# A change to a kernel

A Trainium2 kernel in raw Bass. Each change is traced through the code before it is run; then its result is given, and at the end why.

## The inputs

From the reference program:

~~~python
D_MODEL = 1024
BATCH = 1
SEQ = 256
DEPTH = 2
GRID_W = 64
CTX_LEN = 256
N_MOD = 6
EPS = 1e-6
D_CONV = D_MODEL // 2
CONV_WIDTH = 31
D_POOL = D_MODEL // 2
POOL_WINDOWS = (2, 4, 8, 16)
POOL_GROUP = D_POOL // len(POOL_WINDOWS)
EVEN_IN = 2 * D_CONV + D_POOL
EVEN_MIX = D_CONV + D_POOL
MLA_HEADS = 4
Q_LORA = D_MODEL // 4
KV_LORA = D_MODEL // 8
QK_NOPE = 128
QK_ROPE = 64
V_HEAD = 128
DIFF_HEADS = 4
DIFF_QK = 64
DIFF_V = 128
DIFF_QK_COLS = DIFF_HEADS * 2 * DIFF_QK
Q_COLS = Q_LORA + DIFF_QK_COLS
KV_COLS = KV_LORA + QK_ROPE + DIFF_QK_COLS + DIFF_HEADS * DIFF_V
ODD_IN = Q_COLS + KV_COLS
ODD_MIX = MLA_HEADS * V_HEAD + DIFF_HEADS * DIFF_V
MLA_SCALE = (QK_NOPE + QK_ROPE) ** -0.5
DIFF_SCALE = DIFF_QK ** -0.5
ROPE_BASE = 10000.0
Q_BLOCK = 128
N_EXPERTS = 32
N_GROUPS = 8
EXPERTS_PER_GROUP = N_EXPERTS // N_GROUPS
TOP_K = 2
D_EXPERT = 256
N_EVEN = (DEPTH + 1) // 2
N_ODD = DEPTH // 2
kernel_name = "hybrid_conv_pool_mla_diffattn_moe_dit"
~~~

The reference program's inputs, by name, type and shape:

~~~text
x: float32 [1, 256, 1024]
c: float32 [1, 1024]
ctx: float32 [1, 256, 1024]
c_ctx: float32 [1024]
mod_w: float32 [2, 1024, 6144]
mod_b: float32 [2, 6144]
norm_g: float32 [2, 2, 1024]
even_w_in: float32 [1, 1024, 1536]
conv_dw_w: float32 [1, 31, 512]
conv_dw_b: float32 [1, 512]
conv_ln_g: float32 [1, 512]
conv_ln_b: float32 [1, 512]
pool_w: float32 [1, 4, 128, 128]
pool_scale: float32 [1, 512]
even_w_out: float32 [1, 1024, 1024]
odd_w_in: float32 [1, 1024, 1984]
mla_g_cq: float32 [1, 256]
mla_w_uq: float32 [1, 256, 768]
mla_g_ckv: float32 [1, 128]
mla_w_ukv: float32 [1, 128, 1024]
qk_g_mla: float32 [1, 2, 192]
qk_g_diff: float32 [1, 2, 64]
diff_lambda: float32 [1, 4, 64]
diff_sub_g: float32 [1, 128]
odd_w_out: float32 [1, 1024, 1024]
router_w: float32 [1024, 32]
router_b: float32 [32]
moe_w_gate: float32 [2, 32, 1024, 256]
moe_w_up: float32 [2, 32, 1024, 256]
moe_w_down: float32 [2, 32, 256, 1024]
~~~

## The kernel

This version passes the check below. Parts that the changes do not touch are left out, as marked.

~~~python
from contextlib import ExitStack
import math
import numpy as np
import concourse.bass as bass
from concourse import mybir
P = 128
D = 1024
KC = D // P
NT = 4
HALF = 256
TOK = 512
N_MOD = 6
# ... lines 13 to 21 left out
ST = 64
NOROW = 1024
# ... lines 24 to 31 left out
AX = mybir.AxisListType
# ... lines 33 to 126 left out
def generator_kernel(nc, a, out):
    STREAM = stream_plan()
    where = {u: n for n, u in enumerate(STREAM)}
    PLACES = slot_plan(STREAM)
    with ExitStack() as ctx:
# ... lines 132 to 134 left out
        def sem(name):
            if name not in sems:
                sems[name] = ctx.enter_context(nc.semaphore(name))
            return sems[name]
# ... lines 139 to 146 left out
        X = sb("X", [P, NT, D])
        ring = sb("ring", [P, RING, 4096])
        hT = sb("hT", [P, KC, TOK])
        B = sb("B", [P, 4096])
        GB = sb("GB", [P, 2, D])
# ... lines 152 to 154 left out
        WORK = sb("WORK", [P, 8576])
        small = sb("small", [P, 860])
        smalli = sb("smalli", [P, 72], U32)
        bank = [ctx.enter_context(nc.psum_tensor(f"bank{i}", [P, 512], F32)) for i in range(8)]
        h2d = nc.dram_tensor("h2_rows", (TOK, D), F32, kind="Internal").ap()
        xa = nc.dram_tensor("x_old", (TOK, D), F32, kind="Internal").ap()
        xb = nc.dram_tensor("x_new", (TOK, D), F32, kind="Internal").ap()
        HALVES = "t (h c) -> (t h) c"
        def C(name, lo=0, hi=None):
            s, e = CONST[name]
            return cst[:, s + lo:(e if hi is None else s + hi)]
        ident = C("ident")
        used = [0]
        def cut(n):
            used[0] += n
# ... lines 170 to 176 stand in the diff
            if at == WORK_SLOT:
                return WORK[:, 4480:8576]
            if at == X_SLOT:
                return X[:, :, :].rearrange("p i d -> p (i d)")
# ... lines 181 to 186 left out
        def passed(eng):
            eng.sem_inc(sem("passed"), 1)
# ... lines 189 to 207 left out
            return whole(n, a["down_pack"][L, e])
        def routing(L):
            nt, c, over, ntile = moe_plan(L)
# ... lines 211 to 217 stand in the diff
            used[0] = base
            return r
        ITEMS = ([("ckv", t, 0) for t in range(4)] + [("ql", t, 0) for t in (2, 3)]
# ... lines 221 to 225 left out
        wk = WORK
        big = wk[:, 0:1024]
        onehot = wk[:, 1024:1536]
        brhs = wk[:, 1536:1536 + 4 * 110]
# ... lines 230 to 236 left out
        XG = [hw[0:ST, 1024 * i:1024 * i + 1024] for i in (0, 1)]
# ... lines 238 to 261 left out
        def freed(n):
# ... lines 263 to 269 left out
            if u[0] == "oin":
                return "proj_mm", 1 + max(i for i, it in enumerate(ITEMS) if it[0] == u[1])
# ... lines 272 to 367 left out
        def attention_pe(pe):
# ... lines 369 to 401 left out
            def turn_o(i):
# ... lines 403 to 407 left out
                pe.transpose(bank[6][:, 0:P], OR[i % 2], ident).then_inc(sem("o_turned"), 1)
# ... lines 409 to 417 left out
        def attention_scalar(act, mod_copy):
# ... lines 419 to 443 left out
            for i, (kind, t, p) in enumerate(ITEMS):
# ... lines 445 to 452 left out
                if kind == "vd":
                    act.wait_ge(sem("xs"), 12)
# ... lines 455 to 483 left out
            def o_squares(i):
# ... lines 485 to 488 left out
                act.activation(OR[j], bank[5][:, 0:P], ACT.Square, accum_out=oss[:, j:j + 1]).then_inc(sem("o_squares"), 1)
# ... lines 490 to 503 left out
        def moe_scalar(act, L, gate_rows, experts):
            nt, c, over, ntile = moe_plan(L)
# ... lines 506 to 509 left out
            for i in range(2 * nt):
                act.wait_ge(sem("h2_turned"), 8 * L + i + 1)
                act.activation(B[:, 512 * i:512 * i + 512], bank[3 + i % 2][:, :], ACT.Copy).then_inc(sem("h2_rows"), 1)
# ... lines 513 to 521 left out
        def bump(eng, names):
            for name, n in names:
                eng.sem_inc(sem(name), n)
        def overflow_count(eng, L):
            eng.wait_ge(sem("slots_ready"), L + 1)
# ... lines 527 to 541 left out
        def overflow_pe(pe, L):
            n = overflow_count(pe, L)
            with pe.If(n > 0):
                pe.wait_ge(sem("y_used_0"), GROUPS * (L + 1))
                for name in ("over_gu", "over_down"):
                    pe.sem_inc(sem(f"{name}{L}"), 1)
# ... lines 548 to 579 left out
        def overflow_vector(dve, L):
            c = moe_plan(L)[1]
            n = overflow_count(dve, L)
            with dve.If(n > 0):
                steps = (4, 3)[L]
                dve.sem_inc(sem(f"over_he{L}"), 1)
                dve.sem_inc(sem(f"over_rows{L}"), 1)
                with dve.Fori(0, n) as j:
# ... lines 588 to 597 left out
                    if L == 0:
                        gate = YO[0]
                        dve.scalar_tensor_tensor(out=gate, in0=GM[1], scalar=msk[:, bass.ds(j + 8 * c, 1)], in1=GM[0],
                                                 op0=ALU.mult, op1=ALU.add).then_inc(sem(f"over_t1{L}"), 1)
# ... lines 602 to 604 left out
                    dve.tensor_tensor(YO[0], YO[0], XR[0], ALU.add).then_inc(sem(f"over_rows{L}"), 1)
# ... lines 606 to 621 left out
        def overflow_pool(pool, L, n):
            c = moe_plan(L)[1]
            with pool.If(n > 0):
                with pool.Fori(0, n) as j:
                    pool.tensor_copy(smalli[:, 34:35], smalli[:, bass.ds(j + (4 + 8 * c), 1)])
                    pool.tensor_copy(smalli[:, 35:36], smalli[:, bass.ds(j + (48 + 8 * c), 1)]).then_inc(sem(f"over_index{L}"), 1)
# ... lines 628 to 631 left out
                    grp = pool.value_load(smalli[0:1, bass.ds(j + 26, 1)], min_val=0, max_val=GROUPS - 1)
# ... lines 633 to 651 left out
        def nth(tag):
            return ("a0", "m0", "a1", "m1").index(tag)
        def gates_before(tag):
            return {"a0": 0, "m0": 4, "a1": 6, "m1": 8}[tag]
        def x_tiles(tag):
            return (2, 3) if tag == "m1" else (0, 1, 2, 3)
        def norm_of(tag):
            return int(tag[1]), int(tag[0] == "m"), 3 * int(tag[0] == "m")
        def stream_cols(tag):
            return [(1, 0, 256)] if tag == "m1" else [(0, 0, 256), (1, 256, 512)]
        @block.sync
        def _(sp):
            def load(n, pairs):
                at, before, last = PLACES[n]
                if last is not None:
                    s, v = freed(last)
                    if s in ("gu_done", "down_done"):
                        expert_slot_freed(sp, STREAM[last][1], s, v)
                    else:
                        sp.wait_ge(sem(s), v)
                elif at == WORK_SLOT:
                    save_rows(STREAM[n][1])
                elif at == X_SLOT:
                    L = STREAM[n][1]
                    sp.wait_ge(sem("x_saved"), (64, 96)[L])
                    sp.wait_ge(sem("xs"), (8, 14)[L])
# ... lines 678 to 684 stand in the diff
            sp.dma_start(rows[0:96, 0, :], a["mod_b"].rearrange("i (v p) -> (i v) p", p=P)).then_inc(sem("rows_in"), 16)
            sp.dma_start(rows[0:124, 1, :], a["conv_dw_w"][0].rearrange("t (c p) -> (t c) p", p=P)).then_inc(sem("rows_in"), 16)
            for n, u in enumerate(STREAM):
                if n == 1:
                    sp.wait_ge(sem("rows_in"), 16 * 14)
                if n in (3, 4):
                    tokens = a[("ctx", "x")[n - 3]][0].rearrange("(i p) d -> i p d", p=P)
                    for i in range(2):
                        sp.dma_start(X[:, 2 * (n - 3) + i, :], tokens[i]).then_inc(sem("x_in"), 16)
                if u == ('oin', 'ckv'):
                    sp.wait_ge(sem("moe_done"), 1)
                    for t in range(NT):
                        sp.dma_start(X[:, t, :], xb[t * P:(t + 1) * P, :]).then_inc(sem(f"x_back_{t // 2}"), 16)
                load(n, load_sources(u) if u[0] not in ("gu", "down") else expert_sources(u[1], u[2], n, u[0]))
            sp.wait_ge(sem("x_saved"), 96)
        @block.tensor
        def _(pe):
            pe.wait_ge(sem("rows_in"), 16 * 14)
            pe.wait_ge(sem("const_in"), 16)
            pe.transpose(bank[7][:, 0:128], rows[:, 0, :], ident)
            pe.transpose(bank[7][:, 128:252], rows[0:124, 1, :], ident[0:124, 0:124])
            pe.transpose(bank[7][:, 256:294], rows[0:NROWS3, 2, :], ident[0:NROWS3, 0:NROWS3]).then_inc(sem("par_turned"), 1)
# ... lines 707 to 719 left out
            def mod_turn(i):
# ... lines 721 to 723 left out
                for c in range(4):
                    mm = pe.matmul(bank[7][:, 4 * c:4 * c + 4], MR[:, i % 2, c * P:(c + 1) * P], C("sel"), start=True, stop=True)
# ... lines 726 to 729 left out
            def turn_x(tag, tiles):
                for i in range(len(tiles) // 2):
                    pe.wait_ge(sem("xs"), 4 * nth(tag) + 2 * i + 2)
                    for k in range(KC):
                        u = KC * i + k
# ... lines 735 to 741 stand in the diff
                for s in streams:
                    for h in range(2):
                        if n >= 2:
                            pe.wait_ge(sem("gate_rows"), gates_before(tag) + n - 1)
                        for c in range(4):
                            mm = pe.matmul(bank[banks[n % 2]][:, c * P:(c + 1) * P],
                                           mods[:, L, v, 4 * h + c, s:s + 1].to_broadcast([P, P]), ident, start=True, stop=True)
                        mm.then_inc(sem("gate_mms"), 1)
                        n += 1
            def moe_gates(L, banks):
                for n, col in enumerate((mods[:, 0, 5, :, 0:1], gdiff.unsqueeze(2)) if L == 0 else (mods[:, 1, 5, :, 1:2],)):
                    for c in range(4):
                        for h in range(2):
                            k = 4 * h + c
                            mm = pe.matmul(bank[banks[n]][ST * h:ST * h + ST, c * P:(c + 1) * P], col[:, k, :].to_broadcast([P, ST]), ident,
                                           start=True, stop=True)
                    mm.then_inc(sem("gate_mms"), 1)
            def project_out(L, lhs, tiles, first=0, between=None):
                for h in range(2):
# ... lines 761 to 763 left out
                    for j, t in enumerate(tiles):
                        i = h * len(tiles) + j
# ... lines 766 to 772 left out
            def route(L):
                nt, c, over, ntile = moe_plan(L)
                for i in range(2):
                    pe.wait_ge(sem(f"ht_{i}"), 8 * nth(f"m{L}") + (8, 4)[L])
# ... lines 777 to 781 left out
                for t in range(nt):
                    mm = pe.matmul(bank[2][:, t * 32:t * 32 + 32], MR[:, 0, t * P:(t + 1) * P], C("sel32"), start=True, stop=True)
                mm.then_inc(sem("logits"), 1)
                def h_rows(tiles):
                    for t in tiles:
                        for h in range(2):
# ... lines 788 to 790 left out
                            for k in range(4):
                                mm = pe.transpose(bank[3 + i % 2][:, k * P:(k + 1) * P], hT[:, 4 * h + k, t * P:(t + 1) * P], ident)
                            mm.then_inc(sem("h2_turned"), 1)
# ... lines 794 to 805 stand in the diff
                for t in range(nt):
                    mm = pe.matmul(bank[6][:, 0:5 * ntile], onehot[:, t * P:(t + 1) * P],
                                   brhs[:, t * 5 * ntile:(t + 1) * 5 * ntile], start=t == 0, stop=t == nt - 1)
# ... lines 809 to 814 left out
            def experts(L):
                c = moe_plan(L)[1]
                G0, U0 = GROUPS * L, STEPS * L
                def turn_rows(g, s):
# ... lines 819 to 821 left out
                    elif g and c == 2:
                        pe.wait_ge(sem("hg_1"), G0 + g)
                    for k in range(KC):
                        mm = pe.transpose(bank[0][:, k * ST:(k + 1) * ST], XG[s][:, k * P:(k + 1) * P], ident[0:ST, 0:ST])
                    mm.then_inc(sem(f"hg_turned_{s}"), 1)
                def gate_up(u, s, middle=None):
# ... lines 828 to 835 left out
                    elif u:
                        pe.wait_ge(sem("he_1"), U0 + u)
                    dst = bank[7] if s else bank[1 + u % 2]
                    for k in range(KC):
                        if k == KC // 2 and middle:
                            middle()
                        for x in range(2):
                            mm = pe.matmul(dst[ST * x:ST * x + ST, :], HG[s][:, k, :], slot(units[x])[:, k, :], start=k == 0, stop=k == KC - 1)
                    mm.then_inc(sem(f"gu_done_{s}"), 1)
                def turn_hidden(u, s):
                    pe.wait_ge(sem(f"he_{s}"), U0 + u + 1)
                    for f in range(2):
                        mm = pe.transpose(bank[3 + s][:, f * P:(f + 1) * P], HE[s][:, f * P:(f + 1) * P], ident)
                    mm.then_inc(sem(f"he_turned_{s}"), 1)
                def down(u, s):
# ... lines 851 to 857 left out
                    for f in range(2):
                        for x in range(2):
                            for h in range(2):
                                mm = pe.matmul(bank[5 + s][ST * h:ST * h + ST, :], HET[s][:, f, ST * x:ST * x + ST],
# ... lines 862 to 871 left out
                pe.wait_ge(sem("slots_ready"), L + 1)
# ... lines 873 to 957 left out
            for m in range(4):
                if m == 0:
                    pe.wait_ge(sem("ln_rows"), 4)
                for t in range(NT):
                    mm = pe.transpose(bank[m][:, t * P:(t + 1) * P], LNS[:, t, m * P:(m + 1) * P], ident)
# ... lines 963 to 968 left out
            def layer1_mods(i):
                if i == 1:
                    mod_multiply(6)
                elif i == 2:
# ... lines 973 to 979 left out
            pe.wait_ge(sem("gate_rows"), gates_before("a1"))
            turn_x("m0", range(4))
# ... lines 982 to 985 left out
            turn_x("a1", range(4))
# ... lines 987 to 991 left out
            gates("a1", 1, 2, (1,), (4, 5))
# ... lines 993 to 995 left out
            turn_x("m1", (2, 3))
# ... lines 997 to 1000 left out
        def _(act):
# ... lines 1002 to 1007 left out
                act.dma_start(rows[r - 256:r - 256 + n, 2, :], src).then_inc(sem("rows_in"), 16)
            act.wait_ge(sem("par_ready"), 1)
            act.activation(csg[:, :], par[:, R_CCTX:R_CCTX + 16], ACT.Sigmoid).then_inc(sem("cs_sig"), 1)
# ... lines 1011 to 1022 stand in the diff
                act.activation(MR[:, i % 2, :], bank[6][:, :], ACT.Copy).then_inc(sem("mod_rows"), 1)
            def mod_columns(i):
                L, v = MOD_PAIRS[i]
# ... lines 1026 to 1033 left out
            def hcols(tag):
                L, n, v = norm_of(tag)
                act.wait_ge(sem("gsc"), 2 * L + n + 1)
                for i, (s, lo, hi) in enumerate(stream_cols(tag)):
                    for k in range(0, KC, 2):
                        u = KC * i + k
                        act.wait_ge(sem("turned"), 16 * nth(tag) + u + 1)
# ... lines 1041 to 1050 left out
            def moe_gate_rows(L, banks):
                for n, b in enumerate(banks):
                    act.wait_ge(sem("gate_mms"), gates_before(f"m{L}") + n + 1)
                    act.activation(GM[n], bank[b][:, :], ACT.Copy).then_inc(sem("gate_rows"), 1)
            def experts(L):
# ... lines 1056 to 1070 left out
                act.wait_ge(sem("slots_ready"), L + 1)
# ... lines 1072 to 1147 left out
        def attention_vector(dve, link):
            tt, ts, red = dve.tensor_tensor, dve.tensor_scalar, dve.tensor_reduce
# ... lines 1150 to 1153 left out
            red(lam[:, 0:2], lamp.rearrange("p (a d) -> p a d", a=2), AX.X, ALU.add).then_inc(sem("lam_dots"), 1)
            ts(subs[:, 0:1], par[:, R_SUBG:R_SUBG + 1], 1.0 - LAM_INIT, None, ALU.mult).then_inc(sem("lam_dots"), 1)
# ... lines 1156 to 1182 left out
            def rows_of(i):
# ... lines 1184 to 1197 left out
                if kind == "kvm":
                    two = src[:, :].rearrange("p (h d) -> p h d", h=2)[:, :, 0:P]
                    tt(qn[:, 0:256].rearrange("p (h d) -> p h d", h=2), two, rb_, ALU.mult).then_inc(sem("item_dve"), 1)
                    tt(rt.rearrange("p (h d) -> p h d", h=2), KR[:, t, :].unsqueeze(1).to_broadcast([P, 2, 64]),
                       r.unsqueeze(2).to_broadcast([P, 2, 64]), ALU.mult).then_inc(sem("rows_done"), 1)
# ... lines 1203 to 1218 left out
                else:
                    dve.nop()
                    dve.sem_inc(sem("rows_done"), 1)
# ... lines 1222 to 1238 left out
            def maxima(i):
# ... lines 1240 to 1242 left out
                for m in range(1 + d):
                    ins = red(mx[:, o + m:o + m + 1], bank[o + m][:, :], AX.X, ALU.max)
                link(ins)
                ts(nb[:, o:o + 1 + d], mx[:, o:o + 1 + d], -(MLA_SCALE, DIFF_SCALE)[d], None, ALU.mult).then_inc(sem("max_done"), 1)
            def normalize(i):
# ... lines 1248 to 1251 left out
                if d:
                    link(ins)
                    tt(ri[:, u + 1:u + 2], ri[:, u + 1:u + 2], lam[:, 5:6], ALU.mult)
                    link(ts(EX[:, i % 2, 0, :], EX[:, i % 2, 0, :], ri[:, u:u + 1], None, ALU.mult))
                    ins = dve.scalar_tensor_tensor(out=EX[:, i % 2, 0, :], in0=EX[:, i % 2, 1, :], scalar=ri[:, u + 1:u + 2],
                                                   in1=EX[:, i % 2, 0, :], op0=ALU.mult, op1=ALU.add)
                ins.then_inc(sem("probs_ready"), 1)
            def output_rows(i):
# ... lines 1260 to 1268 left out
                ts(OR[i % 2], bank[5][:, 0:P], scale, None, ALU.mult).then_inc(sem("o_rows"), 1)
# ... lines 1270 to 1277 left out
        def _(dve):
            link = Chain(dve, "vector_chain")
            tt, ts, red = dve.tensor_tensor, dve.tensor_scalar, dve.tensor_reduce
# ... lines 1281 to 1293 left out
            def norm_scale(L, n):
                dve.wait_ge(sem("mod_cols"), 6 * L + (2 if n == 0 else 5))
                g = par[:, R_NORM + 16 * L + 8 * n:R_NORM + 16 * L + 8 * n + 8]
# ... lines 1297 to 1311 stand in the diff
                        ts(hT[:, k, lo:hi], bank[u % 4][:, 0:HALF], gsc[:, L, n, k, s:s + 1], mods[:, L, v, k, s:s + 1],
                           ALU.mult, ALU.add).then_inc(sem("ht_1"), 1)
            def add_out(L, streams):
                nj = 2 * len(streams)
                dve.wait_ge(sem("gate_rows"), gates_before(f"a{L}") + 2 * len(streams))
                for h in range(2):
                    for j in range(nj):
                        i = h * nj + j
                        dve.wait_ge(sem("out_mm"), 8 * L + i + 1)
# ... lines 1321 to 1326 stand in the diff
                dve.wait_ge(sem("scored"), L + 1)
                link(tt(r["biased"].rearrange("p (t e) -> p t e", t=nt), r["score"].rearrange("p (t e) -> p t e", t=nt),
                        brow[:, B_RB:B_RB + 32].unsqueeze(1).to_broadcast([P, nt, 32]), ALU.add))
# ... lines 1330 to 1332 left out
                m1, m2, m3 = (r["m12"][:, nt * 8 * i:nt * 8 * i + nt * 8] for i in range(3))
                tt(hi, b4[:, :, :, 0], b4[:, :, :, 1], ALU.max)
                link(tt(lo, b4[:, :, :, 0], b4[:, :, :, 1], ALU.min))
                tt(m1, hi[:, :, 0], hi[:, :, 1], ALU.max)
# ... lines 1337 to 1339 left out
                link(tt(r["gs"], m1, m2, ALU.add))
                v8 = lambda x: x.rearrange("p (t g) -> p t g", t=nt)
                over8 = lambda x: x.unsqueeze(2).to_broadcast([P, nt, 8])
                link(red(r["gm"], v8(r["gs"]), AX.X, ALU.max))
# ... lines 1344 to 1350 stand in the diff
                    link(tt(big[:, 0:nt * 32].rearrange("p (g e) -> p g e", e=4), src.rearrange("p (g e) -> p g e", e=4),
                            G.unsqueeze(2).to_broadcast([P, nt * 8, 4]), ALU.mult))
                    link(red(dst[:, 0:nt * 4].rearrange("p (t e) -> p t e", t=nt),
                             big[:, 0:nt * 32].rearrange("p (t g e) -> p t e g", t=nt, g=8), AX.X, ALU.add))
                s4 = r["sel4"][:, 0:nt * 4].rearrange("p (t e) -> p t e", t=nt)
                cmp_ = big[:, 0:nt * 16].rearrange("p (t e j) -> p t e j", t=nt, e=4)
                eq_ = big[:, 64:64 + nt * 16].rearrange("p (t e j) -> p t e j", t=nt, e=4)
                sj = s4.unsqueeze(2).to_broadcast([P, nt, 4, 4])
                se = s4.unsqueeze(3).to_broadcast([P, nt, 4, 4])
                tt(cmp_, sj, se, ALU.is_gt)
                link(tt(eq_, sj, se, ALU.is_equal))
                link(tt(eq_.rearrange("p t e j -> p t (e j)"), eq_.rearrange("p t e j -> p t (e j)"),
                        C("tie").unsqueeze(1).to_broadcast([P, nt, 16]), ALU.mult))
                link(tt(cmp_.rearrange("p t e j -> p (t e j)"), cmp_.rearrange("p t e j -> p (t e j)"), eq_.rearrange("p t e j -> p (t e j)"), ALU.add))
                w4 = r["w4"][:, 0:nt * 4]
                link(red(w4, cmp_.rearrange("p t e j -> p (t e) j"), AX.X, ALU.add))
                link(dve.scalar_tensor_tensor(out=w4, in0=w4, scalar=2.0, in1=r["sc1"][:, 0:nt * 4], op0=ALU.is_lt, op1=ALU.mult))
                w4t = w4.rearrange("p (t e) -> p t e", t=nt)
# ... lines 1369 to 1413 stand in the diff
                link(red(r["gov"][:, 0:over], big[:, 0:8 * over].rearrange("p (j g) -> p j g", g=8), AX.X, ALU.add))
# ... lines 1415 to 1427 stand in the diff
                def group_cols(g, s):
                    dve.wait_ge(sem(f"hg_turned_{s}"), G0 + g + 1)
                    dve.tensor_copy(HG[s].rearrange("p k s -> p (k s)"), bank[0][:, :]).then_inc(sem(f"hg_{s}"), 1)
# ... lines 1431 to 1438 left out
                def out_rows(g, s):
# ... lines 1440 to 1442 left out
                    if L == 0:
                        at, gate = c * g + s, YO[s]
                        link(dve.scalar_tensor_tensor(out=gate, in0=GM[1], scalar=msk[:, at:at + 1], in1=GM[0],
                                                      op0=ALU.mult, op1=ALU.add))
# ... lines 1447 to 1450 left out
                    dve.tensor_tensor(YO[s], YO[s], XR[s], ALU.add).then_inc(sem(f"y_rows_{s}"), 1)
# ... lines 1452 to 1482 left out
            norm_scale(0, 0)
            norm_rows("a0")
            for m in range(4):
# ... lines 1486 to 1490 left out
                for j in range(TAPS):
# ... lines 1492 to 1495 left out
                    if j == 0:
                        ins = ts(acc, src, w, par[:, R_DWB + m:R_DWB + m + 1], ALU.mult, ALU.add)
                    elif j == 1:
                        ins = ts(acc, src, w, None, ALU.mult)
                    else:
                        ins = dve.scalar_tensor_tensor(out=acc, in0=src, scalar=w, in1=acc, op0=ALU.mult, op1=ALU.add)
                    ins.then_inc(sem("tap_done"), 1)
                dve.wait_ge(sem("tap_done"), (m + 1) * TAPS)
                tt(CV[:, m, :], ACC[0], ACC[1], ALU.add).then_inc(sem("conv_done"), 1)
                dve.wait_ge(sem("conv_done"), m + 1)
            for t in range(NT):
# ... lines 1507 to 1510 left out
            for t in range(NT):
                ts(LNS[:, t, :], bank[t][:, :], mv[:, 2 * t:2 * t + 1], lrs[:, t:t + 1], ALU.subtract, ALU.mult).then_inc(sem("ln_rows"), 1)
            dve.wait_ge(sem("mod_cols"), 6)
            tt(gdiff, mods[:, 0, 5, :, 1], mods[:, 0, 5, :, 0], ALU.subtract).then_inc(sem("gate_diff"), 1)
# ... lines 1515 to 1522 stand in the diff
            overflow_vector(dve, 0)
# ... lines 1524 to 1531 stand in the diff
            overflow_vector(dve, 1)
        @block.gpsimd
        def _(pool):
            link = Chain(pool, "pool_chain")
            pool.dma_start(cst[:, :], a["const"][:, 0:NCONST - 4 * HALF]).then_inc(sem("const_in"), 16)
# ... lines 1537 to 1547 stand in the diff
                        i = h * len(tiles) + j
# ... lines 1549 to 1564 stand in the diff
                        put_new(pool, L, s, 48 + g * c + s).then_inc(sem(f"y_stored_{s}"), 16)
                def old_rows(g):
                    for s in range(c):
# ... lines 1568 to 1571 left out
                def gather(g):
                    for s in range(c):
                        if g:
                            pool.wait_ge(sem(f"gathered_{s}"), 128 * L + 16 * g)
# ... lines 1576 to 1581 stand in the diff
                for g in range(GROUPS):
                    if g + 2 < GROUPS:
                        gather(g + 2)
# ... lines 1585 to 1590 left out
                pool.sem_inc(sem("moe_done"), 1)
            pool.wait_ge(sem("const_in"), 16)
            rstd_of("a0")
# ... lines 1594 to 1600 left out
            invcnt = B[:, 2048:2048 + 4 * HALF]
            pool.dma_start(invcnt, a["const"][:, NCONST - 4 * HALF:]).then_inc(sem("const_in"), 16)
            pool.wait_ge(sem("const_in"), 32)
            for g, w in enumerate(WINDOWS):
# ... lines 1605 to 1608 left out
                while k < w:
                    width -= k
                    dst = TA if src is not TA else TB
                    link(pool.tensor_tensor(dst[:, :, 0:width], src[:, :, 0:width], src[:, :, k:k + width], ALU.add))
# ... lines 1613 to 1615 left out
                link(pool.tensor_tensor(dst[:, :, 0:HALF], src[:, :, PADP - w // 2:PADP - w // 2 + HALF],
                                        invcnt[:, g * HALF:(g + 1) * HALF].unsqueeze(1).to_broadcast([P, 2, HALF]), ALU.mult))
                pool.tensor_tensor(s3, dst[:, :, 0:HALF], PP[:, g, :, PADP:PADP + HALF], ALU.subtract).then_inc(sem("pooled"), 1)
            pool.wait_ge(sem("ln_stats"), NT)
# ... lines 1620 to 1626 stand in the diff
                if kind == "vd":
                    continue
                c = count(i, NORMED)
# ... lines 1630 to 1633 left out
                power(r, ssq[:, 8 * (c % 2):8 * (c % 2) + n], n, 1.0 / w, "rs_ready")
            for i, (d, h, t) in enumerate(UNITS):
                if d:
# ... lines 1637 to 1643 stand in the diff
        "diff_lambda", "diff_sub_g", "router_w", "router_b"]
def packed(inputs):
    def cols(w, pieces):
# ... lines 1647 to 1661 left out
    d = np.asarray(inputs["moe_w_down"]).reshape(2, EXPERTS // 2, 2, 2, P, D)
    out["down_pack"] = d.transpose(0, 1, 4, 2, 3, 5).reshape(2, EXPERTS // 2, P, 4096)
    return {n: np.ascontiguousarray(v) for n, v in out.items()}
def kernel(**inputs):
# ... lines 1666 to 1673 left out
    out = nc.dram_tensor("latents", (1, HALF, D), F32, kind="ExternalOutput").ap()
# ... lines 1675 to 1677 left out
~~~

## The check

Each version is built for the chip and then run in the instruction-level simulator with its race detector on. The run must end, and the outputs must be finite and agree with the reference within bounds. A version can fail by a data race, a semaphore race, a deadlock, NaN or inf, wrong values, a read of memory that it has not written, or a refusal by the build. The simulator fills memory that was never written with NaN and refuses most reads of bytes that still belong to an earlier tile. The race detector takes semaphore waits and drains, with what follows from them, as order. Queue order serves between TensorE's matmuls and transposes, except in the row-tile case below; on another engine it does not order a compute instruction's write after an earlier compute instruction's read, whatever the distance. It also counts as data races, when nothing orders them, two engines on one PSUM bank and 32-partition quadrant, reads included; two matmuls from different row tiles of one tiling mode into one bank and quadrant; and two Pool instructions in which different Q7 cores both read or both write the same 16 partitions, the cores being counted from each operand's start partition. A wait on an engine's compute instruction covers its earlier compute instructions. Most reads of SBUF or PSUM bytes last written under another tensor's name are refused, padding included.

## Change 1, to the kernel above

~~~diff
--- before.py
+++ after.py
@@ -170,7 +170,7 @@
             return small[:, used[0] - n:used[0]]
         ss = cut(4)
         rstd = cut(4)
-        XS = B[:, :].rearrange("p (i d) -> p i d", i=NT)
+        XS = {"a": B[:, :].rearrange("p (i d) -> p i d", i=NT), "m": WORK[:, 0:4096].rearrange("p (i d) -> p i d", i=NT)}
         mixT = B[:, :].rearrange("p (m t) -> p m t", m=8)
         def flat(n):
             at = PLACES[n][0]
@@ -211,7 +211,7 @@
             base = used[0]
             r = {}
             for name, w in (("score", nt * 32), ("biased", nt * 32), ("hl", nt * 16 * 2), ("m12", nt * 8 * 3), ("gs", nt * 8),
-                            ("gm", nt), ("G", nt * 8), ("sel4", nt * 8), ("w4", nt * 8), ("wsum", nt), ("winv", nt),
+                            ("gm", nt), ("G", nt * 8 + 8), ("sel4", nt * 8), ("w4", nt * 8), ("wsum", nt), ("winv", nt),
                             ("sc1", nt * 8), ("rank", nt), ("q", nt), ("m", nt), ("tile", nt), ("isov", nt), ("tmp", nt * 2), ("ov", 8),
                             ("excl", 8), ("posf", nt), ("gov", 8)):
                 r[name] = cut(w)
@@ -678,7 +678,7 @@
                 for dst, src in pairs:
                     sp.dma_start(dst, src).then_inc(sem(f"weights_in{at}"), 16)
             def save_rows(L):
-                sp.wait_ge(sem("x_done"), L + 1)
+                sp.wait_ge(sem("x_added"), (8, 12)[L])
                 for j, t in enumerate(x_tiles(f"m{L}")):
                     sp.dma_start(xa[j * P:(j + 1) * P, :], X[:, t, :]).then_inc(sem("x_saved"), 16)
             sp.dma_start(rows[96:128, 0, :], a["norm_g"].rearrange("i n (c p) -> (i n c) p", p=P)).then_inc(sem("rows_in"), 16)
@@ -735,7 +735,7 @@
                         if u >= 4:
                             pe.wait_ge(sem(f"ht_{k % 2}"), 8 * nth(tag) + u // 2 - 1)
                         for j in range(2):
-                            mm = pe.transpose(bank[u % 4][:, j * P:(j + 1) * P], XS[:, tiles[2 * i + j], k * P:(k + 1) * P], ident)
+                            mm = pe.transpose(bank[u % 4][:, j * P:(j + 1) * P], XS[tag[0]][:, tiles[2 * i + j], k * P:(k + 1) * P], ident)
                         mm.then_inc(sem("turned"), 1)
             def gates(tag, L, v, streams, banks):
                 n = 0
@@ -794,12 +794,11 @@
                 h_rows(range(nt // 2))
                 pe.wait_ge(sem("groups"), L + 1)
                 G = routing(L)["G"]
-                for t in range(nt):
-                    for s in range(t + 1):
-                        mm = pe.matmul(bank[5][:, 8 * t:8 * t + 8], C("lower") if s == t else C("ones"),
-                                       G[:, 8 * s:8 * s + 8], start=s == 0, stop=s == t)
+                n8 = 8 * nt + 8
+                pe.matmul(bank[5][:, 0:n8], C("lower"), G[:, 0:n8], start=True, stop=False)
                 for s in range(nt):
-                    mm = pe.matmul(bank[5][:, 64:72], C("ones"), G[:, 8 * s:8 * s + 8], start=s == 0, stop=s == nt - 1)
+                    mm = pe.matmul(bank[5][:, 8 * s + 8:n8].rearrange("p (b g) -> p b g", g=8), C("ones"),
+                                   G[:, 8 * s:8 * s + 8].unsqueeze(1).to_broadcast([P, nt - s, 8]), start=False, stop=s == nt - 1)
                 mm.then_inc(sem("ranks"), 1)
                 h_rows(range(nt // 2, nt))
                 pe.wait_ge(sem("onehot"), L + 1)
@@ -1011,12 +1010,12 @@
             def square_rows(tag):
                 if tag == "a0":
                     act.wait_ge(sem("x_in"), 64)
-                elif tag != "a1":
-                    act.wait_ge(sem("x_done"), norm_of(tag)[0] + 1)
-                for t in x_tiles(tag):
+                for j, t in enumerate(x_tiles(tag)):
+                    if tag[0] == "m":
+                        act.wait_ge(sem("x_added"), 8 * norm_of(tag)[0] + len(x_tiles(tag)) + j + 1)
                     if tag == "a1":
                         act.wait_ge(sem(f"x_back_{t // 2}"), 32)
-                    act.activation(XS[:, t, :], X[:, t, :], ACT.Square,
+                    act.activation(XS[tag[0]][:, t, :], X[:, t, :], ACT.Square,
                                    accum_out=ss[:, t:t + 1]).then_inc(sem("ss"), 1)
             def mod_copy(i):
                 act.wait_ge(sem("mod_mm"), i + 1)
@@ -1297,15 +1296,19 @@
                 for s in range(2):
                     ins = dve.scalar_tensor_tensor(out=gsc[:, L, n, :, s], in0=mods[:, L, 3 * n + 1, :, s], scalar=1.0, in1=g, op0=ALU.add, op1=ALU.mult)
                 ins.then_inc(sem("gsc"), 1)
+            def scaled(tag, j):
+                t = x_tiles(tag)[j]
+                dve.wait_ge(sem("rstd"), 4 * nth(tag) + j + 1)
+                ts(XS[tag[0]][:, t, :], X[:, t, :], rstd[:, t:t + 1], None, ALU.mult).then_inc(sem("xs"), 1)
             def norm_rows(tag):
                 L, n, v = norm_of(tag)
-                t = x_tiles(tag)
-                for i in range(len(t) // 2):
-                    dve.wait_ge(sem("rstd"), 2 * nth(tag) + i + 1)
-                    for j in t[2 * i:2 * i + 2]:
-                        ts(XS[:, j, :], X[:, j, :], rstd[:, j:j + 1], None, ALU.mult).then_inc(sem("xs"), 1)
+                if tag[0] == "a":
+                    for j in range(4):
+                        scaled(tag, j)
                 dve.wait_ge(sem("gsc"), 2 * L + n + 1)
                 for i, (s, lo, hi) in enumerate(stream_cols(tag)):
+                    if tag[0] == "m" and i == len(stream_cols(tag)) - 1:
+                        scaled(tag, len(x_tiles(tag)) - 1)
                     for k in range(1, KC, 2):
                         u = KC * i + k
                         dve.wait_ge(sem("turned"), 16 * nth(tag) + u + 1)
@@ -1321,6 +1324,8 @@
                         if i >= 2:
                             dve.wait_ge(sem("x_added"), 8 * L + i - 1)
                         tt(OUTT[i % 2], bank[OUT_BANKS[L][i % 2]][:, :], GB[:, streams[j // 2], 512 * h:512 * h + 512], ALU.mult).then_inc(sem("out_used"), 1)
+                        if h == 1 and j:
+                            scaled(f"m{L}", j - 1)
             def route(L):
                 nt, c, over, ntile = moe_plan(L)
                 r = routing(L)
@@ -1344,7 +1349,8 @@
                 link(tt(v8(m1), v8(r["gs"]), over8(r["gm"]), ALU.is_equal))
                 link(tt(v8(m2), v8(m1), C("gdown").unsqueeze(1).to_broadcast([P, nt, 8]), ALU.mult))
                 link(red(r["gm"], v8(m2), AX.X, ALU.max))
-                G = r["G"]
+                G = r["G"][:, 0:8 * nt]
+                link(dve.memset(r["G"][:, 8 * nt:8 * nt + 8], 0.0))
                 tt(v8(G), v8(m2), over8(r["gm"]), ALU.is_equal).then_inc(sem("groups"), 1)
                 dve.wait_ge(sem("groups"), L + 1)
                 for src, dst in ((r["biased"], r["sel4"]), (r["score"], r["sc1"])):
@@ -1369,45 +1375,46 @@
                 link(red(r["wsum"], w4t, AX.X, ALU.add))
                 link(dve.reciprocal(r["winv"], r["wsum"]))
                 link(tt(w4t, w4t, r["winv"].unsqueeze(2).to_broadcast([P, nt, 4]), ALU.mult))
+                gid = r["tmp"][:, nt:2 * nt]
+                link(tt(v8(big[:, 0:nt * 8]), v8(G), C("gup").unsqueeze(1).to_broadcast([P, nt, 8]), ALU.mult))
+                link(red(gid, v8(big[:, 0:nt * 8]), AX.X, ALU.add))
+                link(ts(gid, gid, float(c), None, ALU.mult))
+                vals = r["sel4"][:, 0:5 * nt].rearrange("p (t v) -> p t v", t=nt)
+                dve.tensor_copy(vals[:, :, 0:1], C("tok", 0, nt).unsqueeze(2))
+                link(dve.tensor_copy(vals[:, :, 1:5], w4t))
                 dve.wait_ge(sem("ranks"), L + 1)
                 nthr = nt * 2 - 1
+                totals = bank[5][:, 8 * nt:8 * nt + 8]
                 link(tt(big[:, 0:nt * 8], bank[5][:, 0:nt * 8], G, ALU.mult))
                 link(red(r["rank"], v8(big[:, 0:nt * 8]), AX.X, ALU.add))
+                link(tt(big[:, 0:nt * nthr].rearrange("p (t s) -> p t s", t=nt), r["rank"].unsqueeze(2).to_broadcast([P, nt, nthr]),
+                        C("thr", 0, nthr).unsqueeze(1).to_broadcast([P, nt, nthr]), ALU.is_ge))
+                link(red(r["q"], big[:, 0:nt * nthr].rearrange("p (t s) -> p t s", t=nt), AX.X, ALU.add))
+                link(dve.scalar_tensor_tensor(out=r["m"], in0=r["q"], scalar=-float(ST), in1=r["rank"], op0=ALU.mult, op1=ALU.add))
+                tt(onehot[:, 0:nt * P].rearrange("p (t s) -> p t s", t=nt), C("iota64").unsqueeze(1).to_broadcast([P, nt, P]),
+                   r["m"].unsqueeze(2).to_broadcast([P, nt, P]), ALU.is_equal)
                 no = nthr - (c - 1)
-                link(tt(big[:, 0:8 * no].rearrange("p (g s) -> p g s", g=8), bank[5][:, 64:72].unsqueeze(2).to_broadcast([P, 8, no]),
+                link(tt(big[:, 0:8 * no].rearrange("p (g s) -> p g s", g=8), totals.unsqueeze(2).to_broadcast([P, 8, no]),
                         C("thr", c - 1, nthr).unsqueeze(1).to_broadcast([P, 8, no]), ALU.is_gt))
                 link(red(r["ov"], big[:, 0:8 * no].rearrange("p (g s) -> p g s", g=8), AX.X, ALU.add))
                 link(tt(big[:, 0:64].rearrange("p (g j) -> p g j", g=8), C("before").rearrange("p (g j) -> p g j", g=8),
                         r["ov"].unsqueeze(1).to_broadcast([P, 8, 8]), ALU.mult))
                 link(red(r["excl"], big[:, 0:64].rearrange("p (g j) -> p g j", g=8), AX.X, ALU.add))
-                link(tt(big[:, 0:nt * nthr].rearrange("p (t s) -> p t s", t=nt), r["rank"].unsqueeze(2).to_broadcast([P, nt, nthr]),
-                        C("thr", 0, nthr).unsqueeze(1).to_broadcast([P, nt, nthr]), ALU.is_ge))
-                link(red(r["q"], big[:, 0:nt * nthr].rearrange("p (t s) -> p t s", t=nt), AX.X, ALU.add))
-                link(dve.scalar_tensor_tensor(out=r["m"], in0=r["q"], scalar=-64.0, in1=r["rank"], op0=ALU.mult, op1=ALU.add))
-                link(ts(r["isov"], r["q"], float(c), None, ALU.is_ge))
-                for i, vec in enumerate((r["excl"], C("gup"))):
-                    link(tt(v8(big[:, 0:nt * 8]), v8(G), vec.unsqueeze(1).to_broadcast([P, nt, 8]), ALU.mult))
-                    link(red(r["tmp"][:, i * nt:(i + 1) * nt], v8(big[:, 0:nt * 8]), AX.X, ALU.add))
-                ex, gid = r["tmp"][:, 0:nt], r["tmp"][:, nt:2 * nt]
-                link(dve.scalar_tensor_tensor(out=ex, in0=gid, scalar=-float(c), in1=ex, op0=ALU.mult, op1=ALU.add))
+                ts(r["isov"], r["q"], float(c), None, ALU.is_ge)
+                tt(r["tile"], r["q"], gid, ALU.add)
+                link(tt(v8(big[:, 0:nt * 8]), v8(G), r["excl"].unsqueeze(1).to_broadcast([P, nt, 8]), ALU.mult))
+                ex = r["tmp"][:, 0:nt]
+                link(red(ex, v8(big[:, 0:nt * 8]), AX.X, ALU.add))
+                link(tt(ex, ex, gid, ALU.subtract))
                 link(dve.scalar_tensor_tensor(out=ex, in0=ex, scalar=7.0 * c, in1=r["isov"], op0=ALU.add, op1=ALU.mult))
-                link(dve.scalar_tensor_tensor(out=r["tile"], in0=gid, scalar=float(c), in1=r["q"], op0=ALU.mult, op1=ALU.add))
                 link(tt(r["tile"], r["tile"], ex, ALU.add))
-                vals = big[:, 0:5 * nt].rearrange("p (t v) -> p t v", t=nt)
                 mask = big[:, 32:32 + nt * ntile].rearrange("p (t n) -> p t n", t=nt)
-                dve.tensor_copy(vals[:, :, 0:1], C("tok", 0, nt).unsqueeze(2))
-                dve.tensor_copy(vals[:, :, 1:5], w4[:, 0:4 * nt].rearrange("p (t e) -> p t e", e=4))
-                tt(onehot[:, 0:nt * P].rearrange("p (t s) -> p t s", t=nt), C("iota64").unsqueeze(1).to_broadcast([P, nt, P]),
-                   r["m"].unsqueeze(2).to_broadcast([P, nt, P]), ALU.is_equal)
                 link(tt(mask, C("iota", 0, ntile).unsqueeze(1).to_broadcast([P, nt, ntile]),
                         r["tile"].unsqueeze(2).to_broadcast([P, nt, ntile]), ALU.is_equal))
-                for t in range(nt):
-                    o = t * 5 * ntile
-                    ins = tt(brhs[:, o:o + 5 * ntile].rearrange("p (v n) -> p v n", v=5), mask[:, t].unsqueeze(1).to_broadcast([P, 5, ntile]),
-                             vals[:, t].unsqueeze(2).to_broadcast([P, 5, ntile]), ALU.mult)
-                ins.then_inc(sem("onehot"), 1)
+                tt(brhs[:, 0:5 * nt * ntile].rearrange("p (t v n) -> p t v n", t=nt, v=5), mask.unsqueeze(2).to_broadcast([P, nt, 5, ntile]),
+                   vals.unsqueeze(3).to_broadcast([P, nt, 5, ntile]), ALU.mult).then_inc(sem("onehot"), 1)
                 if c == 2:
-                    ts(smalli[:, 40:48], bank[5][:, 64:72], float(ST), None, ALU.is_gt)
+                    ts(smalli[:, 40:48], totals, float(ST), None, ALU.is_gt)
                 link(tt(r["excl"], r["excl"], r["ov"], ALU.add))
                 link(tt(big[:, 0:8 * over].rearrange("p (j g) -> p j g", g=8), r["excl"].unsqueeze(1).to_broadcast([P, over, 8]),
                         C("iota", 0, over).unsqueeze(2).to_broadcast([P, over, 8]), ALU.is_le))
@@ -1415,13 +1422,13 @@
                 ts(smalli[:, 26:26 + over], r["gov"][:, 0:over], float(GROUPS - 1), None, ALU.min)
                 dve.tensor_copy(smalli[:, 33:34], r["excl"][:, 7:8])
                 dve.wait_ge(sem("slots"), L + 1)
+                ts(smalli[:, 4:4 + ntile], bank[6][:, 0:ntile], float(NOROW), None, ALU.add).then_inc(sem("rows_known"), 1)
                 for x in range(2):
                     dve.tensor_copy(cwt[ST * x:ST * x + ST, 0:2 * ntile].rearrange("p (n q) -> p q n", q=2),
                                     bank[6][ST * x:ST * x + ST, ntile:5 * ntile].rearrange("p (q x n) -> p x q n", q=2, x=2)[:, x])
                 if L == 0:
                     ts(msk, bank[6][:, 0:ntile], float(HALF - NOROW), None, ALU.is_ge)
-                ts(smalli[:, 48:48 + ntile], bank[6][:, 0:ntile], 2.0, C("hoff"), ALU.mult, ALU.add)
-                ts(smalli[:, 4:4 + ntile], bank[6][:, 0:ntile], float(NOROW), None, ALU.add).then_inc(sem("slots_ready"), 1)
+                ts(smalli[:, 48:48 + ntile], bank[6][:, 0:ntile], 2.0, C("hoff"), ALU.mult, ALU.add).then_inc(sem("slots_ready"), 1)
             def experts(L):
                 c = moe_plan(L)[1]
                 G0, U0 = GROUPS * L, STEPS * L
@@ -1515,8 +1522,8 @@
             for m in range(4):
                 dve.wait_ge(sem("ln_sig"), m + 1)
                 tt(mixT[:, m, :], mixT[:, m, :], SGL[m % 2], ALU.mult).then_inc(sem("mix_done"), 1)
+            norm_scale(0, 1)
             add_out(0, (0, 1))
-            norm_scale(0, 1)
             norm_rows("m0")
             route(0)
             experts(0)
@@ -1524,8 +1531,8 @@
             norm_scale(1, 0)
             norm_rows("a1")
             attention_vector(dve, link)
+            norm_scale(1, 1)
             add_out(1, (1,))
-            norm_scale(1, 1)
             norm_rows("m1")
             route(1)
             experts(1)
@@ -1537,11 +1544,13 @@
             def power(dst, src, n, scale, name):
                 link(pool.tensor_scalar(dst, src, scale, EPS, ALU.mult, ALU.add))
                 pool.tensor_tensor(dst, dst, C("half", 0, 1).to_broadcast([P, n]), ALU.pow).then_inc(sem(name), 1)
+            def rstd_tile(tag, j):
+                t = x_tiles(tag)[j]
+                pool.wait_ge(sem("ss"), 4 * nth(tag) + j + 1)
+                power(rstd[:, t:t + 1], ss[:, t:t + 1], 1, 1.0 / D, "rstd")
             def rstd_of(tag):
-                t = x_tiles(tag)
-                for i in range(len(t) // 2):
-                    pool.wait_ge(sem("ss"), 4 * nth(tag) + 2 * i + 2)
-                    power(rstd[:, t[2 * i]:t[2 * i] + 2], ss[:, t[2 * i]:t[2 * i] + 2], 2, 1.0 / D, "rstd")
+                for j in range(len(x_tiles(tag))):
+                    rstd_tile(tag, j)
             def add_out(L, tiles):
                 for h in range(2):
                     for j, t in enumerate(tiles):
@@ -1549,16 +1558,15 @@
                         pool.wait_ge(sem("out_used"), 8 * L + i + 1)
                         x = X[:, t, 512 * h:512 * h + 512]
                         pool.tensor_tensor(x, x, OUTT[i % 2], ALU.add).then_inc(sem("x_added"), 1)
-                pool.wait_ge(sem("x_added"), 8 * L + 2 * len(tiles))
-                pool.sem_inc(sem("x_done"), 1)
+                        if h == 1:
+                            rstd_tile(f"m{L}", j)
             def experts(L):
                 nt, c, over, ntile = moe_plan(L)
                 for t in range(nt):
                     pool.wait_ge(sem("h2_rows"), 8 * L + 2 * t + 2)
                     pool.dma_start(h2d[t * P:(t + 1) * P, :], B[:, t * D:(t + 1) * D]).then_inc(sem("h2_stored"), 16)
                 pool.wait_ge(sem("h2_stored"), 64 * L + 16 * nt)
-                pool.wait_ge(sem("slots_ready"), L + 1)
-                pool.wait_ge(sem("x_saved"), (64, 96)[L])
+                pool.wait_ge(sem("rows_known"), L + 1)
                 def store(g):
                     for s in range(c):
                         pool.wait_ge(sem(f"y_rows_{s}"), 8 * L + g + 1)
@@ -1576,6 +1584,8 @@
                             pool.wait_ge(sem(f"hg_turned_{s}"), 8 * L + g)
                         take_rows(pool, L, s, 4 + g * c + s).then_inc(sem(f"gathered_{s}"), 16)
                 gather(0)
+                pool.wait_ge(sem("slots_ready"), L + 1)
+                pool.wait_ge(sem("x_saved"), (64, 96)[L])
                 old_rows(0)
                 gather(1)
                 n = overflow_count(pool, L)
@@ -1620,7 +1630,6 @@
             link(pool.tensor_scalar(lrs[:, :], mv.rearrange("p (t a) -> p a t", a=2)[:, 1], EPS, None, ALU.add))
             pool.tensor_tensor(lrs[:, :], lrs[:, :], C("half", 0, 1).to_broadcast([P, 4]), ALU.pow).then_inc(sem("ln_rstd"), 1)
             add_out(0, (0, 1, 2, 3))
-            rstd_of("m0")
             experts(0)
             rstd_of("a1")
             for i, (kind, t, p) in enumerate(ITEMS):
@@ -1637,7 +1646,6 @@
                     pool.wait_ge(sem("o_squares"), i - 7)
                     power(ors[:, i % 2:i % 2 + 1], oss[:, i % 2:i % 2 + 1], 1, 1.0 / P, "o_rstd")
             add_out(1, (2, 3))
-            rstd_of("m1")
             experts(1)
 _INS = ["x", "c", "ctx", "c_ctx", "mod_b", "norm_g", "conv_dw_w", "conv_dw_b", "conv_ln_g", "conv_ln_b",
         "pool_w", "pool_scale", "mla_g_cq", "mla_g_ckv", "qk_g_mla", "qk_g_diff",
~~~

### Trace

1. The hunks, in order.
- `XS` becomes a dict: "a" in `B`, "m" in `WORK[:, 0:4096]`.
- `routing`: "G" grows by 8 columns of `small`.
- `save_rows` waits `x_added` 8 or 12 instead of `x_done`.
- `turn_x` reads `XS[tag[0]]`.
- `route` on PE: rank matmuls in bank 5 become one start matmul plus nt accumulating ones.
- `square_rows` waits `x_added` per tile.
- DVE: `scaled`, a new `norm_rows`, and `scaled` calls inside `add_out`.
- DVE `route`: memset of the G tail, reordered arithmetic, `vals` moved to "sel4", one `brhs` product, new semaphore `rows_known`.
- `norm_scale(L, 1)` moves before `add_out`.
- Pool: `rstd_tile`, calls inside `add_out`, `x_done` gone, first gather behind `rows_known`.

2. `x_added` counts. Pool makes 8 increments in layer 0 and 4 in layer 1, so totals are 8 and 12, matching `(8, 12)[L]`. Squares of m0 wait 5, 6, 7, 8. The h=1 add of tile j is i=4+j and gives 5+j. For m1 the waits are 11 and 12, and i=2+j gives 8+3+j. Both halves of the tile are then added, since a wait on the later Pool instruction covers earlier ones.

3. `ss`, `rstd`, `xs`. Increments are 4, 4, 4, 2 for a0, m0, a1, m1. Bases `4 * nth(tag)` are 0, 4, 8, 12. `ss` waits `base + j + 1`, `rstd` likewise. `xs` ends at 8 after m0 and 14 after m1, which is what the `X_SLOT` load waits. The retained wait of 12 in attention is a1's end.

4. Can the new loop of engines lock? Layer 0, i=4: DVE gives `out_used` 5, Pool gives `x_added` 5 and waits `ss` 5. ACT squares tile 0. DVE at i=5 gives `out_used` 6 and then waits `rstd` 5, which Pool supplies before taking i=5. Middle, i=6: `scaled(m0, 1)` waits 6, supplied after Pool's i=5. Last, i=7: `scaled(m0, 2)` waits 7. Tile 3 waits 8 in `norm_rows` at stream 1, and PE's second half of `turn_x` needs `xs` 8. Stream 0 needs only `xs` 6, already there.

5. What if ACT sits in `moe_gate_rows` before its squares? With two output banks, PE's i=7 would need `out_used` about 6, which DVE gives before its first `scaled` wait, so PE could finish the projection and go on to the gates. In layer 1 all four `out_used` precede the first `scaled`. The waits inside `project_out` and the ACT order are left out. No cycle is visible.

6. `norm_scale(0, 1)` waits `mod_cols` 5, and DVE already waited 6. `norm_scale(1, 1)` waits 11; the place of the last layer 1 columns is left out. `gsc` still rises in the order 1, 2, 3, 4, and the readers wait 2L+n+1.

7. ACT square writes `XS["m"]` in WORK, DVE overwrites after `rstd`, PE reads after `xs`. The write-after-write goes through `ss` and `rstd`. Earlier convolution and attention users of WORK: ACT starts only after the h=1 add, which follows PE's h=0 products and DVE's and Pool's previous work. The `WORK_SLOT` starts at 4480, beyond 4096. Where `OUTT` and `GM` lie is left out, so an overlap with live bytes cannot be shown.

8. `big`, `onehot` and `brhs` sit under XS. DVE first writes `big` after `scored`, which follows the logits, and PE issues those after `turn_x`. `onehot` and `brhs` come after `ranks`. Closed.

9. Does earlier `xs` let PE reuse a bank too soon? m0's `turn_x` starts at `xs` 6, given after DVE's i=6 but before its i=7 read of `bank[OUT_BANKS[0][1]]`. PE then writes banks 0 to 3. Formerly `xs` 6 implied every output read was issued and done. This is a real loosening of what `xs` 6 proves: if `OUT_BANKS[0][1]` is one of 0 to 3 it is a bank race unless another wait orders PE after that read. The constant is left out, as are the PE lines around the projection. In layer 1 `turn_x` needs `xs` 14, after all reads, so that side closes.

10. Rank sums, nt=4: n8=40. The start matmul clears the bank's bits on all four quadrants and writes lower·G_t to blocks 0 to 3 and zero to block 4. s=0 adds ones·G_0 to blocks 1 to 4, s=1 to 2 to 4, s=3 to block 4. Output width is 8·(nt−s), equal to the broadcast moving operand. Block 4 is the total. The Trainium skill's PSUM page states that a matmul without `first_mm` adds where the bit is set, and all 40 columns are set. It also says `last_mm` has no effect on hardware, so on the chip stopping over one block is harmless. Matmuls complete in order.

11. The tail of G: `link(dve.memset(...))` precedes the product with `groups`, so PE reads written zeros. DVE's local `G` is cut to 8·nt, so `v8(G)` divides correctly.

12. Space in `small`: for nt=4 the routing widths sum to 716, leaving 144 columns of 860 for the base. The remaining cuts are left out, so no total forms; growth is 8 columns.

13. DVE arithmetic. `gid` is now c·group; `tile = q + gid`, `ex = (excl − gid + 7c)·isov`. The old form gives the same. `vals` takes 20 of the 32 "sel4" columns, after every sel4 reader was linked. `vals` first column is unlinked, but the next linked copy covers it. `mask` is `big[:, 32:120]`, and its prior readers are linked. The unlinked `isov` and `tile` writes are covered by the following link before use.

14. The single `brhs` product has three free dimensions, as `tt(cmp_, sj, se, ...)` has. Layout t, v, n matches PE's `t * 5 * ntile` slices. Its increment also covers `onehot`.

15. `rows_known` follows the write of `smalli[:, 4:26]`. Pool's `gather(0)` reads only these indices and waits for `h2_stored`, so all h2 rows are in DRAM. DVE then writes `smalli[:, 48:]`, disjoint. `old_rows(0)` still follows both `slots_ready` and `x_saved`. `slots_ready` is now on the last write of the block and covers cwt, msk and both index sets. The gather lands in `XG`; after `rows_known` the printed DVE lines touch only cwt, msk and smalli.

16. Pool's new rstd instructions all start at partition 0, so each core stays on its own partitions; the in-place power is linked. ACT's `ss` column write follows `x_added`, after Pool's a0 reads. `rstd` column rewrites follow DVE's a0 use through `out_used`.

17. Weighing: every printed count, value and order agrees. The riskiest new access is the `XS["m"]` write under live projection; the `x_added` wait at i=4+j orders it after the printed users. The early bank use in step 9 and the placement of `OUTT` and `GM` rest on unprinted constants. On the printed lines the forecast is a pass, with that reserve.

Verdict before the run: it passes the check (chance of passing: 64 in 100).

### Result

The version passed the check. It also gave the right result on a Trainium2 chip.

## Why change 1 passed

A near version failed with a data race:

~~~text
RaceCondition: Single-core race (core 0)
WRITE(B) without proper synchronization with prior op READ(B) which is PE instruction #368, but this WRITE is only synchronized with PE instructions through #363.
Prior Instruction I-838 :  PE Matmult out=[dt.float32@bank5_set:[[512, 128], [1, 512]]] in=[dt.float32@ring_set+16384:[[28672, 128], [1, 512]], dt.float32@B_set+128:[[4096, 128], [1, 128]]] start_tensor_calc=False stop_tensor_calc=False tile_size=(128, 128) tile_position=(0, 0) 
[cut]
~~~

From that version to this one:

~~~diff
--- before.py
+++ after.py
@@ -171,5 +171,5 @@
         ss = cut(4)
         rstd = cut(4)
-        XS = B[:, :].rearrange("p (i d) -> p i d", i=NT)
+        XS = {"a": B[:, :].rearrange("p (i d) -> p i d", i=NT), "m": WORK[:, 0:4096].rearrange("p (i d) -> p i d", i=NT)}
         mixT = B[:, :].rearrange("p (m t) -> p m t", m=8)
         def flat(n):
@@ -736,5 +736,5 @@
                             pe.wait_ge(sem(f"ht_{k % 2}"), 8 * nth(tag) + u // 2 - 1)
                         for j in range(2):
-                            mm = pe.transpose(bank[u % 4][:, j * P:(j + 1) * P], XS[:, tiles[2 * i + j], k * P:(k + 1) * P], ident)
+                            mm = pe.transpose(bank[u % 4][:, j * P:(j + 1) * P], XS[tag[0]][:, tiles[2 * i + j], k * P:(k + 1) * P], ident)
                         mm.then_inc(sem("turned"), 1)
             def gates(tag, L, v, streams, banks):
@@ -1016,5 +1016,5 @@
                     if tag == "a1":
                         act.wait_ge(sem(f"x_back_{t // 2}"), 32)
-                    act.activation(XS[:, t, :], X[:, t, :], ACT.Square,
+                    act.activation(XS[tag[0]][:, t, :], X[:, t, :], ACT.Square,
                                    accum_out=ss[:, t:t + 1]).then_inc(sem("ss"), 1)
             def mod_copy(i):
@@ -1300,5 +1300,5 @@
                 t = x_tiles(tag)[j]
                 dve.wait_ge(sem("rstd"), 4 * nth(tag) + j + 1)
-                ts(XS[:, t, :], X[:, t, :], rstd[:, t:t + 1], None, ALU.mult).then_inc(sem("xs"), 1)
+                ts(XS[tag[0]][:, t, :], X[:, t, :], rstd[:, t:t + 1], None, ALU.mult).then_inc(sem("xs"), 1)
             def norm_rows(tag):
                 L, n, v = norm_of(tag)
~~~

The place most easily broken is the early square of tile 0. `act.wait_ge(sem("x_added"), ...)` asks for 5 in layer 0. That add follows `out_used` 5 and `out_mm` 5, so it orders the square only after PE's unit i=4. Units 5 to 7 may still be reading `mixT`, which is `B`.

The definition `"m": WORK[:, 0:4096]` keeps it right: the m squares and the `scaled` rows no longer write `B`.

The near version had the same early waits but kept XS in `B` for both tags. Tile 0 of XS is columns 0 to 1023, which hold `mixT` blocks m=0 and m=1 for all tokens. The message's PE read at `B_set+128` is m=0, tokens 128 to 255, so likely unit i=5 (h=1, tile 1) of layer 0. The write was ordered only through PE #363, and the read is #368. The message does not name the writer; likely it is ACT's square of tile 0.

The rule, from the message and the check: a compute instruction's write needs order, from semaphore waits or drains and what follows from them, that covers every earlier read of those bytes by another engine. Before the change, `x_done` came after all eight adds, so all `mixT` reads were finished.

The trace in hindsight. The pass was reached without the central hazard: no step says that `mixT` shares `B` with the old XS.

Step 17's closing reason, "the `x_added` wait at i=4+j orders it after the printed users", is about the write to WORK and is not false for that buffer, but it does not say why `B` is safe. Value 5 covers only units 0 to 4, and units 5 to 7 may still read `mixT`; the move to WORK protects them.

Step 7 came nearest, but stopped at "PE's h=0 products".

The recounts in steps 2, 3, 4, 10 and 12 hold (716 and 144 included).

Steps 5, 6, 7, 9 and 12 rested on left-out lines. The pass settles them for the simulator. For step 9 the message's bank 5 under an odd unit suggests that `OUT_BANKS[0][1]` is outside banks 0 to 3.

To carry over. When a whole-phase wait is split into per-tile waits, list every buffer that the earlier writer shares by alias with reads of the units not yet covered, and check that the new value reaches the last of them or that the buffer has moved.
